# A change to a kernel

A Trainium2 kernel in raw Bass. Each change is traced through the code before it is run; then its result is given, and at the end why.

## The inputs

From the reference program:

~~~python
D_MODEL = 1024
BATCH = 1
SEQ = 1024
DEPTH = 2
DEC_BATCH = 8
DEC_SEQ = 1
PAST_LEN = 2048
PAGE_SIZE = 128
N_AB = (DEPTH + 1) // 2
N_C = DEPTH // 2
D_A = D_MODEL // 2
DK_A = 128
H_A = D_A // DK_A
DV_A = D_A // H_A
CHUNK_A = 64
D_B = D_MODEL // 2
HD_B = 64
H_B = D_B // HD_B
N_KV_B = 2
REP_B = H_B // N_KV_B
CMP_BLOCK = 32
CMP_STRIDE = 16
CMP_HIDDEN = 2 * HD_B
SEL_BLOCK = 64
N_SEL = 16
N_LOCAL = 2
WINDOW = 512
WIN_BLOCK = 128
QB_SEL = 64
D_C = D_MODEL
CHUNK_C = 128
G_C = 8
GC_DIM = D_C // G_C
D_FF = 4 * D_MODEL
A_COLS = 4 * D_A
KV_COLS = 2 * N_KV_B * HD_B
B_COLS = D_B + 3 * KV_COLS + 3 * H_B
AB_COLS = A_COLS + B_COLS
ATT_SCALE = HD_B ** -0.5
EPS = 1e-6
BIG = 1e6
kernel_name = "hgrn2_nsa_gmlp_hybrid_step"
_drawn_inputs = setup_inputs
def setup_inputs(seed: int = 0) -> dict:
    key = jax.random.key(seed)
    ks = jax.random.split(key, 32)
    nrm = lambda k, shape, scale: jax.random.normal(k, shape, jnp.float32) * scale
    n_pages = PAST_LEN // PAGE_SIZE
    n_pool = (DEC_BATCH * n_pages * 5) // 4
    w_buf = min(WINDOW, PAST_LEN)
    page_table = jax.random.permutation(ks[0], n_pool)[:DEC_BATCH * n_pages].reshape(DEC_BATCH, n_pages).astype(jnp.int32)
    return {
        "x_prompt": nrm(ks[1], (BATCH, SEQ, D_MODEL), 1.0),
        "x_sample": nrm(ks[2], (DEC_BATCH, DEC_SEQ, D_MODEL), 1.0),
        "cache_cmp_kv": nrm(ks[3], (N_AB, n_pool, PAGE_SIZE, 2, N_KV_B, HD_B), 1.0),
        "cache_sel_kv": nrm(ks[4], (N_AB, n_pool, PAGE_SIZE, 2, N_KV_B, HD_B), 1.0),
        "state_win_kv": nrm(ks[5], (N_AB, DEC_BATCH, w_buf, 2, N_KV_B, HD_B), 1.0),
        "state_hgrn": nrm(ks[6], (N_AB, DEC_BATCH, H_A, DK_A, DV_A), 0.5),
        "page_table": page_table,
        "norm_mix": 1.0 + nrm(ks[7], (DEPTH, D_MODEL), 0.1),
        "norm_ffn": 1.0 + nrm(ks[8], (DEPTH, D_MODEL), 0.1),
        "norm_final": 1.0 + nrm(ks[9], (D_MODEL,), 0.1),
        "w_in_ab": nrm(ks[10], (N_AB, D_MODEL, AB_COLS), D_MODEL ** -0.5),
        "w_out_ab": nrm(ks[11], (N_AB, D_A + D_B, D_MODEL), (D_A + D_B) ** -0.5),
        "hgrn_lower_bounds": nrm(ks[12], (N_AB, D_A), 0.5),
        "hgrn_norm": 1.0 + nrm(ks[13], (N_AB, DV_A), 0.1),
        "cmp_pe": nrm(ks[14], (N_AB, 2, CMP_BLOCK, HD_B), 0.1),
        "cmp_w1": nrm(ks[15], (N_AB, 2, CMP_BLOCK * HD_B, CMP_HIDDEN), (CMP_BLOCK * HD_B) ** -0.5),
        "cmp_w2": nrm(ks[16], (N_AB, 2, CMP_HIDDEN, HD_B), CMP_HIDDEN ** -0.5),
        "w_in_c": nrm(ks[17], (N_C, D_MODEL, 2 * D_C), D_MODEL ** -0.5),
        "ln_c_g": 1.0 + nrm(ks[18], (N_C, D_C), 0.1),
        "ln_c_b": nrm(ks[19], (N_C, D_C), 0.1),
        "w_s": nrm(ks[20], (N_C, G_C, CHUNK_C, CHUNK_C), CHUNK_C ** -0.5),
        "b_s": 1.0 + nrm(ks[21], (N_C, G_C, CHUNK_C), 0.1),
        "w_out_c": nrm(ks[22], (N_C, D_C, D_MODEL), D_C ** -0.5),
        "w_ffn1": nrm(ks[23], (DEPTH, D_MODEL, D_FF), D_MODEL ** -0.5),
        "w_ffn2": nrm(ks[24], (DEPTH, D_FF, D_MODEL), D_FF ** -0.5),
    }
def setup_inputs(seed=0):
    import zlib
    import numpy as np
    out = dict(_drawn_inputs(seed))
    spreads = {}
    factors = {}
    for name, (base, spread) in spreads.items():
        noise = np.random.default_rng([zlib.crc32(name.encode()), seed]).standard_normal(out[name].shape)
        drawn = base * np.exp(spread * noise) if base else spread * noise
        out[name] = __import__('jax').numpy.asarray(drawn.astype(out[name].dtype))
    for name, factor in factors.items():
        out[name] = (out[name] * factor).astype(out[name].dtype)
    return out
~~~

## The kernel

This version passes the check below. Parts that the changes do not touch are left out, as marked.

~~~python
from contextlib import ExitStack
import concourse.bass as bass
from concourse import mybir
F32 = mybir.dt.float32
F32R = mybir.dt.float32r
BF16 = mybir.dt.bfloat16
I32 = mybir.dt.int32
U8 = mybir.dt.uint8
ALU = mybir.AluOpType
ACT = mybir.ActivationFunctionType
AX = mybir.AxisListType
P = 128
D = 1024
SEQ = 1024
NB = 8
T = SEQ + NB
TC = T // 3
KT = D // P
NT = SEQ // P
NH = 4
# ... lines 21 to 28 left out
UNIT = 1024
def build(nc, x_prompt, x_sample, cache_cmp, cache_sel, state_win, state_hgrn, page_table,
# ... lines 31 to 35 left out
    with ctx:
        A = KT * T * 4
        base = (nc.sbuf_base + 31) // 32 * 32
        R_H = base
        R_X = R_H + A
        R_W = R_X + 2 * A
        R_G = R_W + 2 * 4 * UNIT + 4 * 8 * UNIT
        R_C = R_G + 2 * A
        def at(name, off, shape, dt=F32):
            return nc.alloc_sbuf_tensor_at(name, shape, dt, offset=off)
        cpos = [R_C]
        def const(name, shape, dt=F32):
            n = 1
            for s in shape[1:]:
                n *= s
            n *= {F32: 4, I32: 4, BF16: 2, U8: 1}[dt]
            t = nc.alloc_sbuf_tensor_at(name, shape, dt, offset=cpos[0])
            cpos[0] += (n + 31) // 32 * 32
            assert cpos[0] <= nc.sbuf_usable_end
            return t
        def sem(name):
            return ctx.enter_context(nc.semaphore(name))
        psum = ctx.enter_context(nc.psum_tensor("psum", [P, 8, 512], F32))
# ... lines 59 to 62 left out
        ident = const("ident", [P, P])
        ones = const("ones", [P, P])
        identb = const("identb", [P, P], BF16)
        causal_neg = const("causal_neg", [P, P], BF16)
        window_neg = const("window_neg", [P, P], BF16)
        small = const("small", [P, 5 * KT + 1 + NH])
        gains = small[:, 0:5 * KT].rearrange("p (n k) -> p n k", n=5)
        hgain = small[:, 5 * KT:5 * KT + 1]
        lbound = const("lbound", [P, 2, NH])
        epsc = const("epsc", [P, 1])
# ... lines 73 to 78 stand in the diff
        wraw = at("wraw", R_W, [P, 2, UNIT])
        whl = at("whl", R_W + 8 * UNIT, [P, 4, 2, UNIT], F32R)
# ... lines 81 to 102 left out
        part_hi = [at(f"part_hi{x}", off, [P, 2, HT], F32R) for x, off in enumerate(OPERANDS)]
        part_lo = [at(f"part_lo{x}", off + 2 * 4 * HT, [P, 2, HT], F32R) for x, off in enumerate(OPERANDS)]
        part_raw = [at(f"part_raw{x}", off + 2 * 4 * HT, [P, 2, HT]) for x, off in enumerate(OPERANDS)]
# ... lines 106 to 116 left out
        wsT = at("wsT", R_H + 12288, [P, 8, P])
        bsb = at("bsb", R_H + 16384, [P, 8, P])
# ... lines 119 to 124 stand in the diff
        ytok = at("ytok", R_X + A, [P, NT, D])
        ytok_s = at("ytok_s", R_W, [NB, D])
# ... lines 127 to 129 left out
        s_x = [sem(f"tokens_landed_or_hidden_spilled{part}") for part in range(3)]
        s_xT = sem("token_transposes")
        s_h0 = sem("residual_started")
        w_landed = [sem("w_landed0"), sem("w_landed1")]
        w_hi = sem("w_hi")
# ... lines 135 to 140 stand in the diff
        n_std = sem("norm_std")
        n_r = sem("norm_rstd")
        n_b = sem("norm_rstd_spread")
        n_R = sem("norm_rstd_ready")
        n_hi = sem("norm_hi")
        n_lo = sem("norm_lo")
# ... lines 147 to 149 left out
        s_spill = sem("spilled")
# ... lines 151 to 155 left out
        def link(eng, ins):
            s, k = (dve_c, "dve") if eng == "dve" else (act_c, "act")
            chain[k] += 1
            ins.then_inc(s, 1)
            return s, chain[k]
        stores = [0]
        def store(eng, dst, src):
            stores[0] += 16
            eng.dma_start(dst, src).then_inc(s_out, 16)
        phases = {}
# ... lines 166 to 168 left out
            nunits[0] += n
        for name, n in (("ab_t", 16), ("ab_n", 10), ("ab_out", 8), ("ffn0", 2), ("c_v", 8), ("c_u", 8), ("c_out", 8), ("ffn1", 2)):
# ... lines 171 to 181 stand in the diff
            for x in range(4):
                sp.dma_start(hT[:, 2 * x:2 * x + 2, :].rearrange("p k t -> p (k t)"),
                             h_spill[:, 2 * x * T:(2 * x + 2) * T]).then_inc(s_reload[x], 16)
        def sp_ffn(sp, layer, first):
            w1 = w_ffn1[layer].rearrange("(k p) n -> p k n", p=P)
            w2 = w_ffn2[layer].rearrange("(k p) n -> p k n", p=P)
            def fast_unit(u):
                if u <= 2:
                    if u == 1:
                        sp.wait_ge(w_ready, first + 2)
                    else:
                        sp.wait_ge(unit_done, first - 1)
# ... lines 194 to 197 left out
            def tiles_made(u, m):
                if u == 0:
                    sp.wait_ge(sA, act_at(layer, f"q{m}"))
                elif m == 0:
# ... lines 202 to 255 left out
            sp.dma_start(m_spill, hT[:, :, :].rearrange("p k t -> p (k t)")).then_inc(s_spill, 16)
# ... lines 257 to 366 left out
        def pool_split(pool, first, count):
            def unit(u, o):
                s, r = u % 4, u % 2
                pool.wait_ge(w_landed[r], o * 8 + 16 * (u // 2 + 1))
                if u >= 4:
                    pool.wait_ge(unit_done, o + (u - 3))
                raw = wraw[:, r, :]
# ... lines 374 to 385 left out
                    for j in range(4):
                        unit(start + j, i * 4)
# ... lines 388 to 393 stand in the diff
                    pe.wait_ge(tiles[0], tiles[1] + (k + 1))
                for n, (wh, ah) in enumerate(PASSES):
# ... lines 396 to 407 left out
        def bank_thirds(bank):
            return psum[:, bank, 0:TC]
        def bank_halves(bank):
            return psum[:, bank, 0:TC].rearrange("p (h t) -> p h t", h=2)
        def t_product_pair(pe, slot, rhs, inc, tiles, inside, freed=None, passes=PASSES, halves=False):
            cut, bank_of = (by_halves, bank_halves) if halves else (by_thirds, bank_thirds)
            steps = [(k, b) for k in range(KT) for b in range(2)]
            if freed:
                steps[1], steps[2] = steps[2], steps[1]
            for k, b in steps:
# ... lines 418 to 423 left out
                if freed and k == 0:
                    pe.wait_ge(freed[0], freed[1] + b)
                for n, (wh, ah) in enumerate(passes):
# ... lines 427 to 432 left out
        def n_product(pe, slot, bank, tile, inc, n_inc):
            lo, m = tile * P, (P if tile < NT else NB)
            for k in range(KT):
                for n, (wh, ah) in enumerate(PASSES):
                    w = whl[:, slot:slot + 2, wh, k * P:(k + 1) * P]
                    last = pe.matmul(psum[0:m, bank, 0:256].rearrange("m (a b) -> m a b", a=2),
# ... lines 439 to 444 stand in the diff
                    inside()
                pe.wait_ge(tiles[0], tiles[1] + (k + 1))
                if k == 0:
                    pe.wait_ge(f_h, 7 + t0 // 3 + F0)
                for t in range(t0, t1):
                    for n, (wh, ah) in enumerate(PASSES):
                        last = pe.matmul(psum[:, t, 0:256].rearrange("m (a b) -> m a b", a=2),
                                         (xhi, xlo)[ah][:, k, t * P:(t + 1) * P],
# ... lines 453 to 456 left out
        def act_high(act, n, h_wait, x_free, k0=0, k1=KT):
            for k in range(k0, k1):
                h_wait(act, k)
                if k == 0 and x_free:
                    act.wait_ge(unit_done, x_free)
                act.activation(xhi[:, k, :], hT[:, k, :], ACT.Copy, scale=gains[:, n, k:k + 1]).then_inc(n_hi, 1)
        def act_high_behind(act, n, h_wait, last_unit):
            for k in range(KT):
# ... lines 465 to 467 left out
                else:
                    act.wait_ge(unit_done, last_unit)
                act.activation(xhi[:, k, :], hT[:, k, :], ACT.Copy, scale=gains[:, n, k:k + 1]).then_inc(n_hi, 1)
        def dve_low(dve, n, k):
            dve.wait_ge(n_hi, 8 * n + k + 1)
            dve.scalar_tensor_tensor(xlo[:, k, :], hT[:, k, :], gains[:, n, k:k + 1], xhi[:, k, :].bitcast(F32),
                                     ALU.mult, ALU.subtract).then_inc(n_lo, 1)
# ... lines 475 to 505 left out
        def act_std(act, n):
            act.wait_ge(n_sum, n)
            act.activation(rstd[:, 1, 0:NT], psum[:, 7, 0:NT], ACT.Sqrt, bias=epsc[:, 0:1], scale=1.0 / D).then_inc(n_std, 1)
            act.activation(rstd[0:NB, 1, NT:NT + 1], psum[0:NB, 7, NT:NT + 1], ACT.Sqrt, bias=epsc[0:NB, 0:1],
                           scale=1.0 / D).then_inc(n_std, 1)
        STDS = {0: 2, 2: 4, 4: 6}
        def dve_rstd(dve, n):
            dve.wait_ge(n_std, STDS[n])
            link("dve", dve.reciprocal(rstd[:, 2, 0:NT], rstd[:, 1, 0:NT]))
            dve.reciprocal(rstd[0:NB, 2, NT:NT + 1], rstd[0:NB, 1, NT:NT + 1]).then_inc(n_r, 1)
        n_ss = sem("norm_sums_broadcast")
        n_ms = sem("norm_mean_squares")
        def pe_square_sums_sample(pe, layer):
            pe.wait_ge(n_acc, 7 * (2 * layer + 1))
            pe.matmul(psum[:, 6, 0:NB], ones[:, :], acc_mlp[:, SEQ:T], start=True, stop=True).then_inc(n_ss, 1)
# ... lines 521 to 525 left out
        def dve_factor_sample(dve, layer, dst):
            dve.wait_ge(n_ss, layer + 1)
            dve.tensor_scalar(dst[:, SEQ:T], psum[:, 6, 0:NB], 1.0 / D, EPS, ALU.mult, ALU.add).then_inc(n_ms, 1)
# ... lines 529 to 542 left out
        def act_spread(act, i, dst):
            act.wait_ge(n_b, 2 * i + 1)
            act.activation(dst[:, 0:SEQ].rearrange("p (a t) -> p a t", a=2), psum[:, 6:8, :], ACT.Copy).then_inc(n_R0, 1)
            act.wait_ge(n_b, 2 * i + 2)
            act.activation(dst[:, SEQ:T], psum[:, 6, 0:NB], ACT.Copy).then_inc(n_R, 1)
        n_R0 = sem("norm_rstd_prompt_ready")
        def act_first(act):
# ... lines 550 to 561 left out
            for k, until in enumerate((1, 1, 4, 8, 12, 17, 17, 17)):
# ... lines 563 to 568 left out
                if k == KT - 2:
# ... lines 570 to 572 left out
                    act.activation(rstd[0:NB, 1, NT:NT + 1], rstd[0:NB, 0, NT:NT + 1], ACT.Sqrt, bias=epsc[0:NB, 0:1],
                                   scale=1.0 / D).then_inc(n_std, 1)
# ... lines 575 to 712 left out
        def pe_ffn(pe, layer, first):
# ... lines 714 to 717 left out
            for u in range(1, 16):
                for i in range(7):
                    pair = banks_of(u)[i]
# ... lines 721 to 752 left out
                    for k in range(4):
                        for n, (wh, ah) in enumerate(PASSES):
                            for h in range(2):
                                last = pe.matmul(psum[:, 2 * pair + h, 0:QT], fast_weights(first, u, i, wh)[:, k, :],
                                                 fast_operand(i, ah)[:, k, h * QT:(h + 1) * QT],
                                                 start=(k == 0 and n == 0 and not joins), stop=(k == 3 and n == 2),
                                                 skip_group_check=joins)
# ... lines 760 to 801 left out
        def act_ffn(act, layer, first, behind=None):
            gain = gains[:, 2 * layer + 1, :]
            def high(u, i):
# ... lines 805 to 812 left out
                else:
                    act.wait_ge(v_pool, pool_at(layer, f"{u}." + ("s1", "s2", "s4", "s3")[i - 3]))
                if n < 6:
                    act.wait_ge(unit_done, first + n // 2)
# ... lines 817 to 822 left out
            def first_relu(m):
                act.wait_ge(unit_done, first + 2)
# ... lines 825 to 829 left out
            def rows_free(u):
                if u <= 2:
                    act.wait_ge(s_spill, 16 * (5 + 2 * layer))
# ... lines 833 to 860 left out
            for k in range(4):
                act.activation(ssum[:, S_T1, k, :], hT[:, k, 0:HT], ACT.Copy, scale=gain[:, k:k + 1]).then_inc(sA, 1)
# ... lines 863 to 868 left out
            for k in range(4):
                act.activation(ssum[:, S_T3, k, :], hT[:, k, HT:T], ACT.Copy, scale=gain[:, k:k + 1]).then_inc(sA, 1)
# ... lines 871 to 925 left out
        def last_tile(dve):
            dve.wait_ge(v_pool, pool_at(1, "with_residual"))
            for c in range(3):
                cols = slice(c * TC, (c + 1) * TC)
# ... lines 930 to 933 left out
        def dve_ffn(dve, layer, first, behind=None):
# ... lines 935 to 967 left out
            def rows_free(u):
                if u <= 2:
                    dve.wait_ge(s_spill, 16 * (5 + 2 * layer))
# ... lines 971 to 1055 left out
                dve.tensor_tensor(thirds(hT[:, n, :]), thirds(hT[:, n, :]), pset(n % 2), ALU.add).then_inc(f_h, 1)
                if behind and 1 <= n < 6:
                    behind(n - 1)
# ... lines 1059 to 1069 stand in the diff
        c_us = sem("gmlp_u_scaled")
        c_u = sem("gmlp_u_gelu")
        c_mix = sem("gmlp_mixed")
# ... lines 1073 to 1077 left out
        def sp_gmlp(sp):
            sp.wait_ge(n_lo, 8 * 2 + 8)
            sp.wait_ge(n_sq, 8 * 2)
            sp.dma_start(h_spill, hT[:, :, :].rearrange("p k t -> p (k t)")).then_inc(s_spill, 16)
            sp.wait_ge(s_spill, 16 * 6)
# ... lines 1083 to 1096 left out
        def pool_gmlp_low(pool):
            for g in range(8):
                pool.wait_ge(c_hi, g + 1)
                pool.tensor_tensor(xlo[:, g, :], uT[:, g, :], xhi[:, g, :].bitcast(F32), ALU.subtract)\
                    .then_inc(c_lo, 1)
        def pe_gmlp(pe):
            for pair in range(4):
                u = phases["c_v"] + 2 * pair
                pe.wait_ge(w_ready, u + 2)
                if pair == 0:
# ... lines 1107 to 1120 stand in the diff
                    pe.wait_ge(c_tril, 1)
                    for g in range(8):
# ... lines 1123 to 1125 left out
                u = phases["c_u"] + k
                pe.wait_ge(w_ready, u + 1)
                if k < 2:
                    pe.wait_ge(c_v, 36)
                else:
                    pe.wait_ge(c_us, k - 1)
                t_product(pe, u % 4, k % 2, (xhi, xlo), 0, KT, P, 0, unit_done)
            pe.wait_ge(c_vn, 9)
            pe.wait_ge(c_mw, 9)
            for g in range(8):
# ... lines 1136 to 1143 left out
                pe.matmul(psum[:, s + 2, 0:NB], vCs[:, g * P:(g + 1) * P], i8w[:, g, :],
                          start=True, stop=True).then_inc(c_mix, 1)
            for n in range(KT):
# ... lines 1147 to 1152 left out
                t_product(pe, u % 4, n % 2, (xhi, xlo), 0, KT, P, 0, unit_done, (c_lo, 0) if n == 0 else None,
                          x_free if n == KT - 1 else None)
        def act_gmlp(act):
# ... lines 1156 to 1175 stand in the diff
                act.wait_ge(c_us, k + 1)
                act.activation(uT[:, k, :], uT[:, k, :], ACT.Gelu_apprx_tanh).then_inc(c_u, 1)
# ... lines 1178 to 1180 left out
            for g in range(8):
                act.wait_ge(c_y, g + 1)
                act.activation(xhi[:, g, :], uT[:, g, :], ACT.Copy).then_inc(c_hi, 1)
        def dve_gmlp(dve):
            def scaled(k):
                dve.wait_ge(unit_done, phases["c_u"] + k + 1)
# ... lines 1187 to 1200 stand in the diff
                dve.bn_aggr(vagg[0:m, t, 0:2], vstat[0:m, t, :, :]).then_inc(c_st, 1)
            scaled(0)
# ... lines 1203 to 1209 left out
            for t in range(NT + 1):
                m = P if t < NT else NB
                src = vC[:, t, :] if t < NT else vCs[:, :]
                s, v = link("dve", dve.tensor_scalar(src, src, vagg[0:m, t, 0:1], vagg[0:m, t, 3:4],
                                                     ALU.subtract, ALU.mult))
                dve.wait_ge(s, v)
                s, v = link("dve", dve.tensor_tensor(src, src, lng[0:m, :], ALU.mult))
                dve.wait_ge(s, v)
                dve.tensor_tensor(src, src, lnb[0:m, :], ALU.add).then_inc(c_vn, 1)
# ... lines 1219 to 1225 left out
            for g in range(8):
                b = 3 * (g % 2)
                dve.wait_ge(c_mix, g + 1)
                dve.wait_ge(c_u, g + 1)
# ... lines 1230 to 1235 left out
                u3 = uT[:, g, 0:SEQ].rearrange("p (c t) -> p c t", t=P)
                dve.tensor_tensor(u3, u3, mixed, ALU.mult).then_inc(c_y, 1)
                dve.wait_ge(c_y, g + 1)
            for n in range(KT):
# ... lines 1240 to 1243 left out
                dve.wait_ge(unit_done, phases["c_out"] + n + 1)
# ... lines 1245 to 1255 left out
        kvst_s = at("kvst_s", R_H + 27488, [NB, 256])
        gateT = at("gateT", R_H + 19296, [56, T])
# ... lines 1258 to 1263 stand in the diff
        kE = at("kE", R_X, [P, NH, T])
        hatt = at("hatt", R_X + A, [P, NH, T])
# ... lines 1266 to 1271 left out
        hss = const("hss", [P, 3, NH])
        oss = at("oss", R_H + 32608, [P, 3, NH * NB])
        lmask = const("lmask", [P, 7, 64], U8)
        diag = const("diag", [P, 64])
# ... lines 1276 to 1288 left out
        T_COLS = [0, 3 * 512, 512, 4 * 512]
        N_COLS = [1024, 2560, 2816, 3072, 1280]
        V_PAIR = {0: 0, 4: 256}
        AB_END = phases["ab_n"] + 10
        def sp_ab(sp):
            w = w_in_ab[0]
            units = [wcols(w, T_COLS[j // 4] + P * (j % 4), P) for j in range(16)]
            sp_units(sp, phases["ab_t"] + 2, units[2:4])
            sp.wait_ge(n_lo, 8)
            for x in range(4):
                sp_units(sp, phases["ab_t"] + 4 + x, units[4 + x:5 + x])
                sp.dma_start(h_spill[:, 2 * x * T:(2 * x + 2) * T],
                             hT[:, 2 * x:2 * x + 2, :].rearrange("p k t -> p (k t)")).then_inc(s_spill, 16)
            sp_units(sp, phases["ab_t"] + 8, units[8:])
# ... lines 1303 to 1309 stand in the diff
                sp.wait_ge(a_v, 9 * (x + 2))
                cols = slice(256 * x, 256 * x + 256)
                sp.dma_start(kvs[0:SEQ, cols].rearrange("(i p) c -> p i c", p=P), kvst[:, :, :]).then_inc(a_st, 16)
                sp.dma_start(kvs[SEQ:T, cols], kvst_s[:, :]).then_inc(a_st, 16)
                dst = prompt[x][0, 0].rearrange("(i p) a g d -> p i (a g d)", p=P)
                sp.dma_start(dst, kvst[:, :, :] if x < 2 else kvst[:, 4:8, :]).then_inc(a_st, 16)
                if x < 2:
                    dst = sample[x][0].rearrange("b t a g d -> (b t) (a g d)")
# ... lines 1318 to 1325 stand in the diff
            pe.wait_ge(w_ready, 1)
            inside = {k: lambda k=k: pe_columns(pe, k + 2) for k in range(1, KT - 2)}
# ... lines 1328 to 1330 left out
            t_product_pair(pe, 0, (xhi, xlo), unit_done, (n_lo, 0), inside, passes=((0, 0), (1, 0), (0, 1)))
            for u in range(2, 16):
                pe.wait_ge(w_ready, u + 1)
                pe.wait_ge(a_ps, u - 1)
                t_product(pe, u % 4, u % 2, (xhi, xlo), 0, KT, P, 0, unit_done)
            pe.wait_ge(a_wgs, 4)
            pe.wait_ge(a_ps, 15)
            for k in range(KT):
                for n in range(2):
                    for c in range(3):
                        last = pe.matmul(psum[0:56, c, 0:TC], wgs[:, k, :], (xhi, xlo)[n][:, k, c * TC:(c + 1) * TC],
                                         start=(k == 0 and n == 0), stop=(k == KT - 1 and n == 1))
            last.then_inc(a_g, 1)
            for pair in range(5):
                u = phases["ab_n"] + 2 * pair
# ... lines 1346 to 1353 stand in the diff
                        pe.wait_ge(a_gs, 1)
                    if n == 6:
                        for i in range(NT + 1):
                            m = P if i < NT else NB
                            last = pe.matmul(psum[0:m, 6, 24 * i:24 * i + 24], gateT[:, i * P:i * P + m],
                                             fold[:, :], start=True, stop=True)
# ... lines 1360 to 1367 stand in the diff
            act.activation(lbound[:, 0, :], lbound[:, 1, :], ACT.Exp).then_inc(s_lb, 1)
            for u in range(12):
# ... lines 1370 to 1378 left out
            for t in range(NT + 1):
                m = P if t < NT else NB
                act.activation(gates[0:m, t, :], psum[0:m, 6, 24 * t:24 * t + 24], ACT.Sigmoid,
                               scale=rstd[0:m, 2, t:t + 1]).then_inc(a_gs, 1)
# ... lines 1383 to 1401 left out
        def dve_ab(dve):
# ... lines 1403 to 1405 left out
            for u in range(16):
                kind, j = u // 4, u % 4
                dve.wait_ge(unit_done, u + 1)
                dst = thirds((qT, gT, fT, qB)[kind][:, j, :])
                r = thirds(qB[:, NH - 1, :])
                if kind < 3:
                    dve.tensor_tensor(dst, pset(u % 2), r, ALU.mult).then_inc(a_ps, 1)
                else:
                    dve.scalar_tensor_tensor(dst, pset(u % 2), 0.125, r, ALU.mult, ALU.mult).then_inc(a_ps, 1)
                if u == 1:
                    dve_masks(dve)
                if u == 2:
# ... lines 1418 to 1441 stand in the diff
                        dve.wait_ge(g_f0, NH)
                        for half in range(2):
                            cols = slice(512 * half, 512 * half + 512)
                            dve.tensor_scalar(kE[:, :, cols], fT[:, :, cols], -1.0, 1.0, ALU.mult, ALU.add)\
# ... lines 1446 to 1507 left out
        rows = at("rows", R_W, [P, 2, 4, 512])
# ... lines 1509 to 1558 left out
        def differences(dve, x, part=slice(0, 4)):
# ... lines 1560 to 1593 left out
        def pages(eng, table, dst, numbers, sem_):
# ... lines 1595 to 1599 left out
        def gather(pool, table, dst, b, sem_):
# ... lines 1601 to 1605 left out
        def pool_mid(pool):
# ... lines 1607 to 1611 left out
            pool.wait_ge(unit_done, AB_END)
# ... lines 1613 to 1632 left out
        def dve_mid(dve):
            def place(l, j):
                n = 4 * l + j
                dve.wait_ge(g_mm, n + 1)
                src = psum[:, 5 + n % 2, :].rearrange("p (x t) -> p x t", x=8)
                dst = att[:, 8 * j:8 * j + 8, :]
# ... lines 1639 to 1644 left out
            def update(l, a):
                cols = slice(512 * a, 512 * a + 512)
                if l == 0:
                    dve.tensor_tensor(qT[:, :, cols], qT[:, :, cols], fT[:, :, cols], ALU.mult).then_inc(g_up, 1)
# ... lines 1649 to 1681 left out
            def joined(x):
# ... lines 1683 to 1690 left out
                for z in range(2):
                    own_ = psum[:, 2 + k, 128 * z:128 * z + 128].rearrange("p (g m) -> p g m", g=2)[:, :, 0:n]
                    dst = hid[:, k, :, :].rearrange("p g (m z) -> p z g m", z=2)[:, z, :, 0:min(n, 64)]
# ... lines 1694 to 1697 left out
            def state(c):
                dve.wait_ge(g_kv, c + 1)
                src = psum[:, 6, :].rearrange("p (h e) -> p h e", h=NH)
                if c == 0:
                    dve.tensor_copy(hS[:, 0, :, :], src).then_inc(g_S, 1)
# ... lines 1703 to 1723 left out
            dve.wait_ge(unit_done, AB_END)
            dve.tensor_scalar(kE[:, :, SEQ:T], fT[:, :, SEQ:T], -1.0, 1.0, ALU.mult, ALU.add).then_inc(g_k0, 1)
# ... lines 1726 to 1753 left out
            dve.scalar_tensor_tensor(gT[:, :, SEQ:T], oss[:, 0, :].rearrange("p (h b) -> p h b", h=NH), hgain,
                                     gT[:, :, SEQ:T], ALU.mult, ALU.mult).then_inc(g_ys, 1)
# ... lines 1756 to 1789 left out
        def act_mid(act):
            def pairs(x, part=slice(0, 4)):
                c, k = divmod(x, 2)
                for gi, half, g in half_groups(x)[part]:
# ... lines 1794 to 1796 left out
                    if x < JOINED:
                        dst = xq[k][:, g, :].rearrange("p (e n) -> p e n", e=8)[:, :, 64 * half:64 * half + 64]
                        src = psum[:, gi % 2, :].rearrange("p (n e) -> p e n", e=8)
                    else:
                        dst = xp[k][:, 0:2, :, g, 32 * half:32 * half + 32]
                        src = psum[:, gi % 2, :].rearrange("p (m z e) -> p z e m", z=2, e=8)
                    act.activation(dst, src, ACT.Copy).then_inc(m_xp, 1)
            def gelu(x):
                c, k = divmod(x, 2)
                n = NCMP_P if c == 0 else NCMP_S
                if x < JOINED:
                    act.wait_ge(m_h, x + 1)
                    w = NCMP_P + 2 if c == 0 else NCMP_S
                    src = psum[:, 2 + k, 0:2 * w].rearrange("p (g n) -> p g n", g=2)[:, :, 0:n]
                else:
                    act.wait_ge(m_hp, x - JOINED + 1)
                    src = hid[:, k, :, 0:n]
# ... lines 1814 to 1889 left out
            for j in range(4):
                if j == 2:
                    act.wait_ge(g_ssum, 1)
                    act.activation(oss[:, 2, :], psum[:, 7, 64:64 + NH * NB], ACT.Sqrt, bias=epsc[:, 0:1],
                                   scale=1.0 / P).then_inc(g_sstd, 1)
# ... lines 1895 to 2259 left out
        def pe_nsa(pe):
# ... lines 2261 to 2264 left out
            def scores(n):
                kind, i, h = jobs[n]
                k = soft_no[n]
                B = 2 * (k % 2)
# ... lines 2269 to 2302 left out
                for b0 in range(0, nb, 4):
# ... lines 2304 to 2306 left out
                    bank = B + b0 // 4
                    cols = slice((lo + b0) * P, (lo + b0) * P + w)
                    pe.matmul(psum[:, bank, 0:w], qhl[:, i % 2, h, :], kh[:, bg, cols], start=True, stop=False)
                    last = pe.matmul(psum[:, bank, 0:w], qhl[:, i % 2, h, :], kl[bg][:, cols], start=False, stop=True)
                    if edge:
                        last = pe.matmul(psum[:, bank, 0:P], identb[:, :], window_neg[:, :], start=False, stop=True,
                                         skip_group_check=True)
                    if diag_:
                        c0 = (nb - 1 - b0) * P
                        last = pe.matmul(psum[:, bank, c0:c0 + P], identb[:, :], causal_neg[:, :], start=False, stop=True,
                                         skip_group_check=True)
# ... lines 2318 to 2348 left out
            def values(n):
# ... lines 2350 to 2355 left out
                bank = 6 + gq % 2
# ... lines 2357 to 2460 left out
        def dve_nsa(dve):
            weighted = {}
            def maxima(n):
# ... lines 2464 to 2466 left out
                B = 2 * (k % 2)
# ... lines 2468 to 2867 left out
        def pe_sample(pe):
# ... lines 2869 to 2891 left out
            def values(p):
# ... lines 2893 to 2896 left out
                for e in range(4):
                    for i in range(4):
                        t = slice(32 * i, 32 * i + 32)
                        if selected(p):
                            last = pe.matmul(psum[t, (6, 3)[n // 4], 0:P], pts[:, n % 4, e, t],
                                             srows[BUFFER[n]][i][:, 256 * e + P:256 * e + 2 * P],
                                             start=(n % 4 == 0 and e == 0), stop=(n % 4 == 3 and e == 3),
                                             skip_group_check=True)
                        else:
                            b = 4 * n + i
                            last = pe.matmul(psum[t, 7, P * n:P * n + P], ptw[:, n, e, t],
                                             wrow[(b // 2) % 2][:, b % 2, e, P:2 * P], start=(e == 0), stop=(e == 3),
                                             skip_group_check=True)
                done(last)
            def other_branches():
                pe.wait_ge(sD, DVE_S["ow"])
                pe.matmul(psum[:, 7, 256:256 + R], ident[:, :], zeroc[:, 0:1].to_broadcast([P, R]), start=True, stop=False,
                          skip_group_check=True)
                for b in range(NB):
                    c = slice(256 + b * HB, 256 + b * HB + HB)
                    pe.matmul(psum[:, 7, c], vcs[0:NCMP_S, b, :], ptc[0:NCMP_S, b * HB:(b + 1) * HB], start=False, stop=False,
                              skip_group_check=True)
# ... lines 2919 to 2950 left out
            done(pe.matmul(psum[:, 7, 256:256 + R], kvnew[:, 384:512], pnT[:, :], start=False, stop=True,
                           skip_group_check=True))
# ... lines 2953 to 2965 left out
        def first_out_unit(pe, c, k0, k1):
# ... lines 2967 to 2974 left out
            if c == 2 and k1 == KT:
                last.then_inc(unit_done, 1)
# ... lines 2977 to 3006 left out
        def dve_sample(dve):
# ... lines 3008 to 3048 left out
            for p in range(1, LAST + 1):
# ... lines 3050 to 3054 left out
                if p == 6:
                    dve.wait_ge(sP, PE_S[f"V{place('s3')}"])
# ... lines 3057 to 3106 left out
        def dve_about(dve):
            for n in range(KT):
# ... lines 3109 to 3112 left out
                dve.wait_ge(unit_done, phases["ab_out"] + n + 1)
# ... lines 3114 to 3126 left out
        def pe_columns(pe, k):
            for part, (k0, k1) in enumerate(X_PARTS):
                if k == k0:
                    pe.wait_ge(s_x[part], 16)
# ... lines 3131 to 3142 left out
        def dve_first(dve):
# ... lines 3144 to 3150 left out
            for k in range(KT):
# ... lines 3152 to 3156 left out
                if k == KT - 2:
# ... lines 3158 to 3160 left out
                    dve.tensor_copy(rstd[0:NB, 0, NT:NT + 1], xss[0:NB, 0, NT:NT + 1]).then_inc(x_rd, 1)
# ... lines 3162 to 3206 left out
        def act_last(act):
            act.activation(ysum[:, 2, 0:1], epsc[:, 0:1], ACT.Sqrt, bias=epsc[:, 0:1])
            for s in range(NT + 1):
# ... lines 3210 to 3214 left out
                act.activation(ysum[0:m, 1, s:s + 1], ysum[0:m, 0, s:s + 1], ACT.Sqrt, bias=epsc[0:m, 0:1],
                               scale=1.0 / D).then_inc(y_sq, 1)
        def dve_last(dve):
            dve.wait_ge(y_gr, 16)
            for s in range(NT + 1):
# ... lines 3220 to 3224 left out
                dst = ytok[:, t, :] if t < NT else ytok_s[:, :]
# ... lines 3226 to 3242 left out
        def _(sp):
            for part, (k0, k1) in enumerate(X_PARTS):
                if part < 2:
                    sp_units(sp, phases["ab_t"] + part, [wcols(w_in_ab[0], P * part, P)])
                if part == 0:
# ... lines 3248 to 3253 left out
                sp.dma_start(xtok[:, :, c], x_prompt[0].rearrange("(i p) d -> p i d", p=P)[:, :, c])\
                    .then_inc(s_x[part], 16)
# ... lines 3256 to 3261 left out
            units = [wcols(w_out_ab[0], P * j, P) for j in range(8)]
            sp_units(sp, phases["ab_out"], units[:4])
            sp.wait_ge(sA, ACT_S["hi"])
            sp_reload(sp)
            sp_units(sp, phases["ab_out"] + 4, units[4:])
            sp_ffn(sp, 0, phases["ffn0"])
# ... lines 3268 to 3275 stand in the diff
            sp.wait_ge(c_y, 8)
            store(sp, chunk_v_sample.rearrange("a b c d -> (a b c) d"), vCs[:, :])
            sp.wait_ge(s_out, stores[0])
            sp_reload(sp)
            sp_units(sp, phases["c_out"] + 4, units[4:])
            sp_ffn(sp, 1, phases["ffn1"])
            sp_gain_rows(sp)
            for s, t in enumerate(Y_ORDER):
# ... lines 3284 to 3422 left out
~~~

## The check

Each version is built for the chip and then run in the instruction-level simulator with its race detector on. The run must end, and the outputs must be finite and agree with the reference within bounds. A version can fail by a data race, a semaphore race, a deadlock, NaN or inf, wrong values, a read of memory that it has not written, or a refusal by the build. The simulator fills memory that was never written with NaN and refuses most reads of bytes that still belong to an earlier tile. The race detector takes semaphore waits and drains, with what follows from them, as order. Queue order serves between TensorE's matmuls and transposes, except in the row-tile case below; on another engine it does not order a compute instruction's write after an earlier compute instruction's read, whatever the distance. It also counts as data races, when nothing orders them, two engines on one PSUM bank and 32-partition quadrant, reads included; two matmuls from different row tiles of one tiling mode into one bank and quadrant; and two Pool instructions in which different Q7 cores both read or both write the same 16 partitions, the cores being counted from each operand's start partition. A wait on an engine's compute instruction covers its earlier compute instructions. Most reads of SBUF or PSUM bytes last written under another tensor's name are refused, padding included.

## Change 1, to the kernel above

~~~diff
--- before.py
+++ after.py
@@ -73,6 +73,7 @@
         zeroc = const("zeroc", [P, 1])
         startc = const("startc", [P, 3])
         rstd = const("rstd", [P, 3, NT + 1])
+        xs = const("xs", [P, KT, NB])
         hT = at("hT", R_H, [P, KT, T])
         xhi = at("xhi", R_X, [P, KT, T], F32R)
         xlo = at("xlo", R_X + A, [P, KT, T], F32R)
@@ -119,6 +120,8 @@
         vCs = at("vCs", R_H + 20480, [NB, D])
         ws00 = at("ws00", R_H + 24576, [NB, 8])
         i8w = at("i8w", R_H + 24608, [NB, 8, NB])
+        vpart = at("vpart", R_H + 26624, [NB, 4, 256])
+        vsum = at("vsum", R_H + 30720, [NB, 256])
         vstat = at("vstat", R_H + 24864, [P, 9, 2, 6])
         vagg = at("vagg", R_H + 25760, [P, 9, 4])
         hg = at("hg", R_X, [P, KT, T])
@@ -135,6 +138,8 @@
         w_ready = sem("w_ready")
         unit_done = sem("unit_done")
         part_done = sem("part_done")
+        x_samples = sem("sample_operand_made")
+        raw_free = sem("sample_tile_product")
         n_sq = sem("norm_squares")
         n_acc = sem("norm_squares_added")
         n_sum = sem("norm_sums")
@@ -171,11 +176,13 @@
             plan(name, n)
         def wcols(w, c0, width):
             return w.rearrange("(k p) n -> p k n", p=P)[:, :, c0:c0 + width]
-        def sp_units(sp, first, sources, rows=8):
+        def sp_units(sp, first, sources, rows=8, freed=None):
             for j, src in enumerate(sources):
                 u = first + j
                 if u >= 2:
                     sp.wait_ge(w_ready, u - 1)
+                if freed and j % 2 == 0:
+                    sp.wait_ge(raw_free, freed + j // 2)
                 sp.dma_start(wraw[:, u % 2, :].rearrange("p (k n) -> p k n", k=rows), src)\
                     .then_inc(w_landed[u % 2], 16)
         def sp_reload(sp):
@@ -388,6 +395,7 @@
             for u in range(start + 4 * n, first + count):
                 unit(u, 0)
         PASSES = ((0, 0), (0, 1), (1, 0))
+        SAMPLES_FIRST = (NT,) + tuple(range(NT))
         def t_product(pe, slot, bset, rhs, k0, kn, stride, c0, inc, tiles=None, release=None):
             for k in range(kn):
                 if tiles:
@@ -439,6 +447,18 @@
                                      (xhi, xlo)[ah][:, k, lo:lo + m], w,
                                      start=(k == 0 and n == 0), stop=(k == KT - 1 and n == 2))
             last.then_inc(inc, n_inc)
+        def n_product_samples(pe, bank, x_count):
+            pe.wait_ge(x_samples, x_count)
+            for k in range(KT):
+                q = 32 * (k % 4)
+                last = pe.matmul(psum[q:q + NB, bank, 0:256].rearrange("m (a b) -> m a b", a=2),
+                                 xs[:, k, :], wraw[:, :, k * P:(k + 1) * P],
+                                 start=(k < 4), stop=(k >= 4), skip_group_check=True)
+            last.then_inc(raw_free, 1)
+        def dve_operand_samples(dve, lows):
+            dve.wait_ge(n_lo, lows)
+            dve.tensor_tensor(xs[:, :, :], xhi[:, :, SEQ:T].bitcast(F32), xlo[:, :, SEQ:T].bitcast(F32), ALU.add)\
+                .then_inc(x_samples, 1)
         def n_products_by_k(pe, slot, inc, tiles, inside):
             for k, t0, t1 in [(k, t0, t0 + 3) for t0 in (0, 3) for k in range(4)] + [(k, 0, 6) for k in range(4, KT)]:
                 if k == 5:
@@ -1059,11 +1079,12 @@
             if behind:
                 behind(5)
                 behind(6)
-        part_cv = 40
+        part_cv = 35
         c_in = sem("gmlp_small_landed")
         c_tril = sem("gmlp_tril")
         c_wT = sem("gmlp_ws_transposed")
         c_v = sem("gmlp_v_gelu")
+        c_ss = sem("gmlp_sample_v_summed")
         c_vn = sem("gmlp_v_normed")
         c_st = sem("gmlp_stats")
         c_sd = sem("gmlp_std")
@@ -1107,14 +1128,17 @@
                     n_products_by_k(pe, u % 4, part_done, (n_lo, 8 * 2), lambda: pe_sums(pe, 2))
                 if pair == 1:
                     pe_spread(pe, 1)
-                for t in range(0 if pair else 6, NT + 1):
-                    n = pair * 9 + t
+                for t in range(6, NT + 1) if pair == 0 else SAMPLES_FIRST:
+                    n = pair * 9 + (t if pair == 0 else (t + 1) % 9)
                     if pair == 1 and t == 2:
                         pe_spread_sample(pe, 1)
                     if n >= 6:
                         pe.wait_ge(c_v, n - 5)
-                    n_product(pe, u % 4, n % 6, t, part_done if t < NT else unit_done,
-                              1 if t < NT else 2)
+                    if pair and t == NT:
+                        n_product_samples(pe, n % 6, 2)
+                    else:
+                        full = t == (NT - 1 if pair else NT)
+                        n_product(pe, u % 4, n % 6, t, unit_done if full else part_done, 2 if full else 1)
             for k in range(KT):
                 if k == 1:
                     pe.wait_ge(n_R, 3)
@@ -1156,20 +1180,28 @@
             act_std(act, 2)
             for pair in range(4):
                 u = phases["c_v"] + 2 * pair
-                for t in range(NT + 1):
-                    n = pair * 9 + t
+                for t in SAMPLES_FIRST if pair else range(NT + 1):
+                    n = pair * 9 + ((t + 1) % 9 if pair else t)
                     cols = slice(256 * pair, 256 * pair + 256)
                     if t < NT:
-                        act.wait_ge(part_done, part_cv + 8 * pair + t + 1)
+                        if pair and t == NT - 1:
+                            act.wait_ge(unit_done, u + 2)
+                        elif pair:
+                            act.wait_ge(part_done, part_cv + 8 + 7 * (pair - 1) + t + 1)
+                        else:
+                            act.wait_ge(part_done, part_cv + t + 1)
                         if n == 0:
                             act.wait_ge(n_r, 2)
                         act.activation(vC[:, t, cols], psum[:, n % 6, 0:256], ACT.Gelu_apprx_tanh,
                                        scale=rstd[:, 2, t:t + 1]).then_inc(c_v, 1)
                     else:
-                        act.wait_ge(unit_done, u + 2)
-                        act.wait_ge(s_spill, 16 * 6)
-                        act.activation(vCs[:, cols], psum[0:NB, n % 6, 0:256], ACT.Gelu_apprx_tanh,
-                                       scale=rstd[0:NB, 2, NT:NT + 1]).then_inc(c_v, 1)
+                        if pair:
+                            act.wait_ge(c_ss, pair)
+                        else:
+                            act.wait_ge(unit_done, u + 2)
+                            act.wait_ge(s_spill, 16 * 6)
+                        act.activation(vCs[:, cols], vsum[:, :] if pair else psum[0:NB, n % 6, 0:256],
+                                       ACT.Gelu_apprx_tanh, scale=rstd[0:NB, 2, NT:NT + 1]).then_inc(c_v, 1)
                         if pair == 0:
                             act_spread(act, 1, uT[:, KT - 1, :])
             for k in range(KT):
@@ -1187,14 +1219,25 @@
                 if k == 0:
                     dve.wait_ge(n_R, 3)
                 dve.tensor_tensor(thirds(uT[:, k, :]), pset(k % 2), thirds(uT[:, KT - 1, :]), ALU.mult).then_inc(c_us, 1)
+            def sum_samples(pair):
+                dve.wait_ge(raw_free, 5 + pair)
+                for j in range(4):
+                    s, v = link("dve", dve.tensor_copy(vpart[:, j, :], psum[32 * j:32 * j + NB, (9 * pair) % 6, 0:256]))
+                dve.wait_ge(s, v)
+                if pair > 1:
+                    dve.wait_ge(c_v, 9 * (pair - 1) + 1)
+                dve.tensor_reduce(vsum[:, :], vpart[:, :, :].rearrange("b j c -> b c j"), AX.X, ALU.add).then_inc(c_ss, 1)
+            dve_operand_samples(dve, 8 * 3)
             dve_rstd(dve, 2)
             dve.wait_ge(s_spill, 16 * 6)
             s, v = link("dve", dve.memset(vagg[:, :, :], 1.0))
             dve.wait_ge(s, v)
+            for pair in range(1, 4):
+                sum_samples(pair)
             for t in range(NT + 1):
                 m = P if t < NT else NB
                 src = vC[:, t, :] if t < NT else vCs[:, :]
-                dve.wait_ge(c_v, 27 + t + 1)
+                dve.wait_ge(c_v, 27 + (t + 1) % 9 + 1)
                 for h in range(2):
                     s, v = link("dve", dve.bn_stats(vstat[0:m, t, h, :], src[:, 512 * h:512 * h + 512]))
                 dve.wait_ge(s, v)
@@ -1258,6 +1301,7 @@
         wg_raw = at("wg_raw", R_H + 28512, [P, KT, 24])
         wgs = at("wgs", R_H + 29280, [P, KT, 56], F32R)
         fold = at("fold", R_H + 31072, [56, 24])
+        part_s = at("part_s", R_H + 28512, [NB, 2, 256])
         kvs = nc.dram_tensor("kv_scratch", [T, 768], F32, kind="Internal").ap()
         q_spill = nc.dram_tensor("q_spill", [P, NH * T], F32, kind="Internal").ap()
         q0 = at("q0", R_H + 16384, [P, NH, P])
@@ -1303,7 +1347,8 @@
             sp.wait_ge(s_spill, 16 * 4)
             sp.dma_start(wg_raw[:, :, :], wcols(w, 3328, 24)).then_inc(a_wg, 16)
             units = [wcols(w, N_COLS[j // 2] + P * (j % 2), P) for j in range(10)]
-            sp_units(sp, phases["ab_n"], units[:8])
+            sp_units(sp, phases["ab_n"], units[:2])
+            sp_units(sp, phases["ab_n"] + 2, units[2:6], freed=1)
             prompt = [cmp_prompt, sel_prompt, win_prompt]
             sample = [cmp_sample, sel_sample]
             for x in range(3):
@@ -1318,8 +1363,8 @@
                 else:
                     dst = win_sample[0, :, WIN - 1].rearrange("b a g d -> b (a g d)")
                 sp.dma_start(dst, kvst_s[:, :]).then_inc(a_st, 16)
-                if x == 0:
-                    sp_units(sp, phases["ab_n"] + 8, units[8:])
+                if x < 2:
+                    sp_units(sp, phases["ab_n"] + 6 + 2 * x, units[6 + 2 * x:8 + 2 * x], freed=3 + x)
         def pe_ab(pe):
             first = phases["ab_t"]
             assert first == 0
@@ -1346,8 +1391,8 @@
                 pe.wait_ge(w_ready, u + 2)
                 if pair == 4:
                     pe.wait_ge(a_gs, 2 + NT)
-                for t in range(NT + 1):
-                    n = pair * 9 + t
+                for s, t in enumerate(SAMPLES_FIRST):
+                    n = pair * 9 + s
                     if n == 0:
                         pe.wait_ge(a_ps, 16)
                     if n == 2:
@@ -1360,8 +1405,11 @@
                         last.then_inc(a_g, 1)
                     if n >= 6:
                         pe.wait_ge(a_v, n - 5)
-                    n_product(pe, u % 4, (n + 4) % 6, t, part_done if t < NT else unit_done,
-                              1 if t < NT else 2)
+                    if t == NT:
+                        n_product_samples(pe, (n + 4) % 6, 1)
+                    else:
+                        full = t == NT - 1
+                        n_product(pe, u % 4, (n + 4) % 6, t, unit_done if full else part_done, 2 if full else 1)
         def act_ab(act):
             act_spread(act, 0, qB[:, NH - 1, :])
             act.wait_ge(s_lb0, 1)
@@ -1418,24 +1466,47 @@
                     dve_bounds(dve)
                 if u == 10:
                     dve_gate_weights(dve)
+                    dve_operand_samples(dve, 8)
             dve.wait_ge(dve_c, chain["dve"])
             dve.wait_ge(a_ev, 12)
             for h in range(NH):
                 dve.tensor_scalar(fT[:, h, :], fT[:, h, :], lbound[:, 1, h:h + 1], lbound[:, 0, h:h + 1],
                                   ALU.mult, ALU.add).then_inc(g_f0, 1)
+            def sum_samples(dst, bank):
+                x, y = part_s[:, 0, :], part_s[:, 1, :]
+                def quarter(to, j):
+                    return link("dve", dve.tensor_copy(to, psum[32 * j:32 * j + NB, bank, 0:256]))
+                def add(part):
+                    return link("dve", dve.tensor_tensor(dst, dst, part, ALU.add))
+                quarter(dst, 0)
+                s0, v0 = quarter(x, 1)
+                s1, v1 = quarter(y, 2)
+                dve.wait_ge(s0, v0)
+                s0, v0 = add(x)
+                dve.wait_ge(s0, v0)
+                s2, v2 = add(y)
+                s3, v3 = quarter(x, 3)
+                dve.wait_ge(s3, v3)
+                s0, v0 = add(x)
+                dve.wait_ge(s0, v0)
             for pair in range(5):
                 u = phases["ab_n"] + 2 * pair
-                for t in range(NT + 1):
-                    n = pair * 9 + t
-                    if pair in (2, 3) and t == 0:
+                for s, t in enumerate(SAMPLES_FIRST):
+                    n = pair * 9 + s
+                    if pair in (2, 3) and s == 0:
                         dve.wait_ge(a_st, 64 * (pair - 1))
                     src = psum[0:(P if t < NT else NB), (n + 4) % 6, 0:256]
                     if t < NT:
-                        dve.wait_ge(part_done, 8 * pair + t + 1)
+                        if t == NT - 1:
+                            dve.wait_ge(unit_done, u + 2)
+                        else:
+                            dve.wait_ge(part_done, 7 * pair + t + 1)
                         dst = vH[:, t, V_PAIR[pair]:V_PAIR[pair] + 256] if pair in V_PAIR else kvst[:, t, :]
                     else:
-                        dve.wait_ge(unit_done, u + 2)
+                        dve.wait_ge(raw_free, pair + 1)
                         dst = vHs[:, V_PAIR[pair]:V_PAIR[pair] + 256] if pair in V_PAIR else kvst_s[:, :]
+                        sum_samples(dst, (n + 4) % 6)
+                        src = dst
                     m = P if t < NT else NB
                     dve.tensor_scalar(dst, src, rstd[0:m, 2, t:t + 1], None, ALU.mult).then_inc(a_v, 1)
                     if pair == 4 and t == NT - 1:
@@ -3268,8 +3339,10 @@
             units = [wcols(w_in_c[0], D + P * j, P) for j in range(8)]
             sp_units(sp, phases["c_v"], units[:4])
             sp_gmlp(sp)
-            sp_units(sp, phases["c_v"] + 4, units[4:])
-            sp_units(sp, phases["c_u"], [wcols(w_in_c[0], P * j, P) for j in range(8)])
+            sp_units(sp, phases["c_v"] + 4, units[4:], freed=6)
+            units = [wcols(w_in_c[0], P * j, P) for j in range(8)]
+            sp_units(sp, phases["c_u"], units[:2], freed=8)
+            sp_units(sp, phases["c_u"] + 2, units[2:])
             units = [wcols(w_out_c[0], P * j, P) for j in range(8)]
             sp_units(sp, phases["c_out"], units[:4])
             sp.wait_ge(c_mix, 8)
~~~

### Trace

1. Hunks in order.
   - Const `xs` [P,8,8] F32, 256 B per partition.
   - `vpart` at R_H+26624 and `vsum` at R_H+30720.
   - Semaphores `x_samples` and `raw_free`.
   - `sp_units` gains a `raw_free` wait before each even load.
   - `n_product_samples` multiplies `xs` by raw `wraw` into four PSUM quadrants; `dve_operand_samples` makes `xs`.
   - `part_cv` goes from 40 to 35; `c_ss` is new.
   - `pe_gmlp`, `act_gmlp` and `dve_gmlp` put samples first in pairs 1 to 3.
   - `part_s` is placed at R_H+28512.
   - `sp_ab` splits its loads; `pe_ab` and `dve_ab` put samples first in all five pairs.
   - The main SP body adds `freed=6` and `freed=8`.

2. Space. `vstat` is 432 B from 24864 and ends at 25296. `vagg` is 144 B from 25760 and ends at 25904. `vpart` is 4096 B and ends at 30720; `vsum` ends at 31744, below A = 33024. Among printed names of the gmlp phase nothing overlaps; lines 106 to 116 are left out. The const total cannot be formed, and growth is 256 B.

3. The sample product. Eight matmuls have K=128, M=8, N=256 and output partitions q = 0, 32, 64, 96, 0, 32, 64, 96. Do the four starts clear each other's partial sums? The Trainium skill's PSUM page states that a first matmul clears the bank only on the quadrants its output touches, so k=0..3 clear one quadrant each and k=4..7 add. All use full rows, so there is one row tile and four column tiles, and queue order serves. Both operands are F32. The moving view [P,2,128] matches the output's a=2. The skill does not list fp32 as barred from column tiles.

4. Which raw slots? `wraw[:, r]` holds unit u with r = u%2. Phase starts are ab_n = 16 and c_v = 16+10+8+2 = 36, both even, so slot 0 is the pair's first unit. Landing: PE waits `w_ready, u + 2`, which Pool raises after `w_landed`. The unprinted part of the split is not guessed at.

5. Can SP overwrite `wraw` while PE reads it?
   - Units ab_n+2 and +4 wait `raw_free` 1 and 2; +6 waits 3 and +8 waits 4. Each is the preceding pair's product.
   - After pair 4, the visible mid-phase use of R_W waits `unit_done, AB_END`, reached at t=7 after the sample product in PE order. Lines 3256 to 3261, ahead of the ab_out loads, are left out.
   - In c_v, pair 0 uses no raw product, so pair 1 makes 6. Unit c_v+4 waits 6, c_v+6 waits 7 and c_u+0 waits 8. Every second unit of a pair follows the first on SP. The slots are covered.

6. Does SP's new waiting make a cycle in ab?
   - Loading +4 needs pair 1's product, which needs only units +2 and +3.
   - Then x=0 waits `a_v` 18, and its four stores bring `a_st` to 64, which DVE's pair 2 wants. Unit +6 follows and needs pair 2's product; PE there waits `a_v` 18-5 = 13.
   - Then x=1 waits 27, its stores give 128 for pair 3, and +8 waits pair 3's product (`a_v` 22). The chain only moves forward.

7. Semaphore counts. In ab, `part_done` rises 7 per pair and 35 in all, which equals `part_cv`. DVE waits `7 * pair + t + 1`; pair 4, t=6 gives 35, and t=7 waits `unit_done, u + 2`. In c_v, pair 0 gives 8, six from the by-k product and two for t=6, 7. Pair 3, t=6 needs 35+8+14+7 = 64 and the supply is 35+8+21 = 64. Stats wait 27+(t+1)%9+1: t=0 gives 29, t=7 gives 36, t=8 gives 28, matching n = 28, 35, 27.

8. `xs`. At DVE u=10 it is made after `n_lo` 8; PE waits `x_samples` 1. In gmlp it is remade after `n_lo` 24, and SP's spill, which DVE waits for next anyway, already depends on 24. Earlier PE reads precede `unit_done` values DVE has waited for. The add takes two SBUF inputs starting at partition 0, both written under `xhi` and `xlo`.

9. `part_s` covers 28512 to 30560, over `wg_raw` (to 29280) and part of `wgs` (to 31072). Is the gate product still reading `wgs`? PE issues the gates before pair 0, and DVE waits `raw_free, pair + 1`, covering them. The gate weights' DVE work is ahead of `a_wgs` 4, which PE awaited. `part_s` is written before each read. `kvst_s` ends at exactly 28512.

10. `sum_samples` in ab, by hand: dst, x and y are copied; the wait on x covers dst. `add(x)` is followed by a wait, which also covers y. `add(y)` issues, then x is refilled; x's reader was already waited for. The wait on the refill covers `add(y)`. The last add is waited for before the scaling. Next pair: x's and y's readers are complete. For pairs 2 and 3, `kvst_s` is guarded by the `a_st` wait at s==0, now ahead of the sample.

11. `sum_samples` in gmlp. Queue order on DVE does not order a write after an earlier read, so does pair 2's copy into `vpart` race pair 1's reduce? It waits `raw_free` 7. PE raised that after `c_v` 13, which includes n=9 (the 10th), and ACT did n=9 after `c_ss` 1, the reduce itself. Pair 3: `raw_free` 8 follows `c_v` 22, which includes n=18, after `c_ss` 2. `vsum` is rewritten after `c_v` 10 and 19, when ACT has read it. The chain closes both.

12. PSUM banks. Gmlp samples use 9%6 = 3, 18%6 = 0, 27%6 = 3, the same expression in DVE and PE. Bank 3 is next written at n=15 after `c_v` 10, hence after DVE's copies. In ab, n+6 waits `a_v` n+1, raised after the sum. Only the written eight rows per quadrant are read.

13. Deadlock in gmlp? ACT ends pair 0 inside `act_spread`, waiting `n_b` 4 from `pe_spread_sample` at pair 1, t==2. That is now n=12, and the call precedes n=12's `c_v` wait. Before it, n=9, 10, 11 need `c_v` 4, 5, 6; pair 0 supplies 9. `x_samples` 2 comes from DVE's first gmlp instruction. It cannot stall.

14. Shifted hooks. `if pair == 4 and t == NT - 1` now runs at the end, after `unit_done`, so writing `kE` over `xhi` is safer. In `pe_ab` the n==2 and n==6 hooks keep their banks. Reload over `vpart` and `vsum` follows `c_mix` and `c_y`, after their accesses. Any unseen partial wait on `a_v` is left open.

15. No fault appears in the printed lines. The riskiest access is PE's read of raw `wraw`, closed by `sp.wait_ge(raw_free, freed + j // 2)`; next is `vpart` reuse, closed through `c_ss` and `c_v, n - 5`. The forecast is a pass, with remaining doubt over left-out placements and fp32 in column tiles.

Verdict before the run: it passes the check (chance of passing: 77 in 100).

### Result

The version passed the check. It also gave the right result on a Trainium2 chip.

## Why change 1 passed

A near version failed with a data race:

~~~text
RaceCondition: Single-core race (core 0)
READ(xlo_63) without proper synchronization with prior op WRITE(xlo_63) which is DVE instruction #1309, but this READ is only synchronized with DVE instructions through #1308.
[cut]
~~~

From that version to this one:

~~~diff
--- before.py
+++ after.py
@@ -456,5 +456,6 @@
                                  start=(k < 4), stop=(k >= 4), skip_group_check=True)
             last.then_inc(raw_free, 1)
-        def dve_operand_samples(dve):
+        def dve_operand_samples(dve, lows):
+            dve.wait_ge(n_lo, lows)
             dve.tensor_tensor(xs[:, :, :], xhi[:, :, SEQ:T].bitcast(F32), xlo[:, :, SEQ:T].bitcast(F32), ALU.add)\
                 .then_inc(x_samples, 1)
@@ -1227,5 +1228,5 @@
                     dve.wait_ge(c_v, 9 * (pair - 1) + 1)
                 dve.tensor_reduce(vsum[:, :], vpart[:, :, :].rearrange("b j c -> b c j"), AX.X, ALU.add).then_inc(c_ss, 1)
-            dve_operand_samples(dve)
+            dve_operand_samples(dve, 8 * 3)
             dve_rstd(dve, 2)
             dve.wait_ge(s_spill, 16 * 6)
@@ -1466,5 +1467,5 @@
                 if u == 10:
                     dve_gate_weights(dve)
-                    dve_operand_samples(dve)
+                    dve_operand_samples(dve, 8)
             dve.wait_ge(dve_c, chain["dve"])
             dve.wait_ge(a_ev, 12)
~~~

The easiest place to break was the operand build. `dve_operand_samples` reads `xlo` on the same engine that has just written it in `dve_low`, which ends `.then_inc(n_lo, 1)`. By the Trainium skill's VectorE page, the pipeline drain does not make a same-engine read-after-write safe; a semaphore wait does. The line `dve.wait_ge(n_lo, lows)` supplies it, with 24 in `dve_gmlp` and 8 in `dve_ab`.

The near version lacked that wait. Its message says a read of `xlo_63` follows the write by DVE instruction #1309 but is ordered only through #1308. The reader is not named. Likely it is the `tensor_tensor` called at the start of `dve_gmlp`, and #1309 a `dve_low` of norm 2. The later wait on `s_spill` implies `n_lo` 24, but comes after the read. In `dve_ab` the call was already covered: PE's pair product takes `(n_lo, 0)` tile waits up to 8, and DVE waits on `unit_done` before u = 10.

The other new reuse also closes. Within `ab_n`, and from `c_v` + 4 to the first `c_u` loads, a raw slot that a sample product reads is reloaded only after `sp.wait_ge(raw_free, freed + j // 2)`; after the last `ab_n` pair the printed wait is on `unit_done, AB_END`, and the lines ahead of the `ab_out` loads are left out. Also, `vpart` is rewritten only after a chain through `c_ss` and `c_v`.

The trace in hindsight. Step 8 meets the deciding line, with `n_lo` 24 and 8, but does not say that DVE's own queue leaves the `xlo` read unordered; steps 5 and 11 close the `raw_free` and `vpart` reuse, and their counts hold on recount. The doubt in step 3 over fp32 operands in column tiles is settled by the build's acceptance and the right result on the chip. Steps 2 and 5 rested on left-out placements and loads, in which the check found no fault; step 14 left open any unseen `a_v` wait, likewise.

To carry over. When a change adds a VectorE instruction that reads a buffer VectorE itself has just written, look for a wait on the writer's semaphore before the read, since a wait placed after it or the queue's order does not serve.
